# Two-layer network of gated-linear, convolution and differential-attention branches with FFN

A Trainium2 kernel in raw Bass, and a series of changes to it. Each change is traced through the code, then its result is given.

The kernel runs `DEPTH` = 2 layers over 384 tokens, with one program per engine and hand-written semaphores. The sync queue streams weight pieces into `w_raw`; the scalar engine makes the high part in `w_hi`, GPSIMD makes the remainder in `w_lo`, and the tensor engine forms three products per output and k slice in `mix`. PSUM is one tensor `ps` of eight banks, which the vector and scalar engines read out between matmul groups. Each `Signal` is a semaphore whose `at(layer, n)` gives the threshold `layer * per + n + credit`, and a credit is matched by an opening `sem_inc` on the engine that produces the signal, except that work before the layer loop supplies the credit of `mod_full` and most of that of `mod_used`. A rolled loop of `PAIRS` = 11 trips runs the gated FFN, with `sq` shared between the scalar and vector engines.

## The inputs

The reference program's inputs, by name, type and shape:

~~~text
x_prompt: float32 [1, 128, 1024]
x_sample: float32 [1, 256, 1024]
cache_diff_k: float32 [1, 2, 128, 4, 2, 64]
cache_diff_v: float32 [1, 2, 128, 4, 128]
state_gla: float32 [1, 2, 2, 4, 64, 128]
c: float32 [1, 1024]
c_ctx: float32 [1024]
w_mod: float32 [2, 1024, 6144]
b_mod: float32 [2, 6144]
norm1_g: float32 [2, 1024]
norm2_g: float32 [2, 1024]
w_in: float32 [2, 1024, 7200]
gla_w_a2: float32 [2, 2, 16, 256]
gla_b_a: float32 [2, 2, 256]
gla_norm_g: float32 [2, 128]
conv_w: float32 [2, 31, 512]
conv_b: float32 [2, 512]
conv_ln_g: float32 [2, 512]
conv_ln_b: float32 [2, 512]
diff_lambda: float32 [2, 4, 64]
diff_subln_g: float32 [2, 128]
w_branch: float32 [2, 1536, 1024]
w_out: float32 [2, 1024, 1024]
w_ffn_in: float32 [2, 1024, 5632]
w_ffn_out: float32 [2, 2816, 1024]
final_norm_g: float32 [1024]
~~~

## The kernel

This version passes the check below. Parts that the changes do not touch are left out, as marked.

~~~python
from contextlib import ExitStack
import math
import concourse.bass as bass
from concourse import mybir
F32 = mybir.dt.float32
F32R = mybir.dt.float32r
U8 = mybir.dt.uint8
ALU = mybir.AluOpType
ACT = mybir.ActivationFunctionType
AX_X = mybir.AxisListType.X
P = 128
D = 1024
KD = D // P
DEPTH = 2
TP, TS = 128, 256
T = TP + TS
NT = T // P
H = 4
DK = 64
DV = 128
RANK = 16
CONV = 512
CT = CONV // P
TAPS = 31
PAD = TAPS // 2
HID = 2816
KH = HID // P
EPS = 1e-6
C_GQ, C_GK, C_GV, C_GG, C_LR, C_CA, C_CG, C_DQ, C_DK, C_DV, C_GATE = (
    0, 256, 512, 1024, 1536, 1568, 2080, 2592, 3104, 3616, 4128)
YW = PAD + TP + PAD + TS + PAD
AW = TP + PAD + TS
Y_P, Y_S = PAD, PAD + TP + PAD
A_S = TP + PAD
RAW, SPL = 2, 4
IN_CHUNKS = ([(C_CA, 256), (C_CG, 256), (C_CA + 256, 256), (C_CG + 256, 256), (C_GG, 256), (C_GG + 256, 256),
# ... lines 37 to 39 left out
N_IN = 2 * len(IN_CHUNKS)
N_BR = 12
N_WO = 8
PAIRS = KH // 2
N_FI = 4 * PAIRS
N_FO = KH
BR0, WO0, FI0, FO0 = N_IN, N_IN + N_BR, N_IN + N_BR + N_WO, N_IN + N_BR + N_WO + N_FI
PIECES = FO0 + N_FO
assert PIECES % SPL == 0 and PIECES % RAW == 0
MOD_FIRST = 8
MOD_REST = 16
MODP0 = 2 * MOD_FIRST * DEPTH
MODPL = 2 * MOD_REST
MOD_LAG = 4
LEVELS = 7
ROUNDS = LEVELS + 2
UNITS = [(h, q) for h in range(H) for q in range(NT)]
R_BMOD, R_N1, R_N2, R_BA, R_GN, R_CB, R_LG, R_LB, R_SUB, R_FN, R_END = (
    0, 48, 56, 64, 68, 69, 73, 77, 81, 82, 90)
class Signal:
    def __init__(self, nc, ctx, name, per=1, credit=0):
        self.sem = ctx.enter_context(nc.semaphore(name))
        self.per, self.credit, self.seen = per, credit, 0
    def at(self, layer, n):
        assert n + self.credit >= 1, n
        return self.sem, layer * self.per + (n + self.credit)
    def next(self):
        self.seen = self.seen % self.per + 1
        return self.seen
def memory(nc):
    m = {}
    top = [16512]
    def own(name, shape, dt=F32, size=None):
        n = size or math.prod(shape[1:]) * (1 if dt == U8 else 4)
        m[name] = nc.alloc_sbuf_tensor_at(name, shape, dt, offset=top[0])
        at = top[0]
        top[0] += (n + 31) // 32 * 32
        return at
    def over(name, shape, offset, dt=F32):
        m[name] = nc.alloc_sbuf_tensor_at(name, shape, dt, offset=offset)
# ... lines 80 to 148 left out
def program(nc, x_prompt, x_sample, cache_diff_k, cache_diff_v, state_gla, c, c_ctx, w_mod, b_mod, norm1_g, norm2_g,
# ... lines 150 to 152 left out
    with ExitStack() as ctx:
        m = memory(nc)
        ps = ctx.enter_context(nc.psum_tensor("ps", [P, 8, 512], F32))
        pair = [ps[:, 2 * i:2 * i + 2, 0:T] for i in range(4)]
        flat = [ps[:, 2 * i:2 * i + 2, :].rearrange("p a b -> p (a b)") for i in range(4)]
        def signal(name, per=1, credit=0):
            return Signal(nc, ctx, name, per, credit)
        raw_full = [signal(f"raw_full{i}", 16 * PIECES // RAW) for i in range(RAW)]
# ... lines 161 to 169 left out
        start_a = signal("start_a")
        start_p = signal("start_p")
        rows_in = signal("rows_in", 16 * 11)
        wa_in = signal("wa_in", 32)
        ctx_in = signal("ctx_in", 16 * 4)
        state_in = signal("state_in", 16 * 4)
        rows_t = signal("rows_t", 1, 1)
        keys_t = signal("keys_t")
        small_v = signal("small_v", 3)
        setup_v = signal("setup_v", 7, 1)
        setup_a = signal("setup_a")
        mod_v = signal("mod_v", 2)
        x_part = signal("x_part", 2 * KD)
        x_ready = signal("x_ready", 2 * KD)
        sq_ready = signal("sq_ready", 2 * KD)
        sq_used = signal("sq_used", 2 * KD, 2)
# ... lines 186 to 198 left out
        crstd = signal("crstd", 2)
        conv_normed = signal("conv_normed", 2 * CT)
        conv_sig = signal("conv_sig", CT)
        conv_out = signal("conv_out", CT)
        conv_hi_a = signal("conv_hi_a")
        conv_lo_v = signal("conv_lo_v")
        z_done = signal("z_done", 1, 1)
        zb = signal("zb", 4)
        za = signal("za", 3)
        decay = signal("decay", 2)
        scan = signal("scan", 12)
        etot_a = signal("etot_a", 2)
        built = signal("built", 4 * LEVELS + 4)
# ... lines 212 to 228 left out
        o_hi = signal("o_hi", 2)
        o_lo = signal("o_lo", 2)
        rot_done = signal("rot_done", 4)
        roped = signal("roped", 12)
        kT_done = signal("kT_done")
        k_rows = signal("k_rows")
        kv_out = signal("kv_out", 32, 1)
        sc_done = signal("sc_done", 12)
        mx_v = signal("mx_v", 24)
        ex_a = signal("ex_a", 24)
        w_v = signal("w_v", 48)
        tp_done = signal("tp_done", 12)
        wt_a = signal("wt_a", 12)
        pv_done = signal("pv_done", 12, 1)
        gsig = signal("gsig", 3)
        gated = signal("gated", N_BR)
        summed = signal("summed", 8)
        merged_a = signal("merged_a", 4)
        merged_v = signal("merged_v", 4)
        silu_a = signal("silu_a", PAIRS, 1)
        u_v = signal("u_v", PAIRS, 1)
        uhi_a = signal("uhi_a", PAIRS)
        ulo_v = signal("ulo_v", PAIRS, 1)
        fin_a = signal("fin_a")
        fin_v = signal("fin_v")
        fin_p = signal("fin_p")
        y_out = signal("y_out")
        def keys_of(q):
            return P if q == 0 else T
        block = ctx.enter_context(nc.Block())
        @block.sync
        def _(sp):
            sp.sem_inc(kv_out.sem, 1)
            for src, dst in ((k_ident, "ident"), (k_rope, "rope"), (k_swap, "swap"), (k_masks, "masks_in")):
                sp.dma_start(m[dst][:], src).then_inc(const_in.sem, 16)
            sp.dma_start(m["rows"][0:8, 0, :], c_ctx.rearrange("(k p) -> k p", p=P)).then_inc(first_in.sem, 16)
            sp.dma_start(m["rows"][8:16, 0, :], c.rearrange("b (k p) -> (b k) p", p=P)).then_inc(first_in.sem, 16)
            sp.dma_start(m["stage"][:, 0, :], x_prompt[0]).then_inc(first_in.sem, 16)
            sp.dma_start(m["stage"][:, 1:3, :], x_sample[0].rearrange("(t p) d -> p t d", p=P)).then_inc(first_in.sem, 16)
            def mod_piece(layer, n, chunk):
                sp.dma_start(m["mod_raw"][:, n % 2, :].rearrange("p (k n) -> p k n", k=4),
                             w_mod[layer, (n % 2) * 512:(n % 2 + 1) * 512, 256 * chunk:256 * chunk + 256]
                             .rearrange("(k p) n -> p k n", p=P)).then_inc(mod_full[n % 2].sem, 16)
# ... lines 272 to 276 left out
            with sp.Fori(0, DEPTH) as l:
                sp.get_value_cache().nocache = True
                def piece(s, src):
                    sp.wait_ge(*hi_ready.at(l, s - RAW + 1))
                    sp.wait_ge(*lo_ready.at(l, s - RAW + 1))
                    k, n = src.shape[0] // P, src.shape[1]
                    sp.dma_start(m["w_raw"][:, s % RAW, 0:k * n].rearrange("p (k n) -> p k n", k=k),
                                 src.rearrange("(k p) n -> p k n", p=P)).then_inc(raw_full[s % RAW].sem, 16)
                sp.wait_ge(start_p.sem, 1)
                sp.wait_ge(*rows_t.at(l, 0))
                row = 0
                for src in (b_mod[l].rearrange("(r p) -> r p", p=P), norm1_g[l].rearrange("(r p) -> r p", p=P),
# ... lines 289 to 296 left out
                sp.dma_start(m["rows"][0:TAPS * CT, 1, :], conv_w[l].rearrange("w (r p) -> (w r) p", p=P)
                             ).then_inc(rows_in.sem, 16)
                sp.wait_ge(*kv_out.at(l, 0))
                for s in range(N_IN):
                    col, width = IN_CHUNKS[s // 2]
# ... lines 302 to 306 left out
                    if s == 2:
                        sp.wait_ge(start_v.sem, 4)
                        sp.wait_ge(*z_done.at(l, 0))
                        sp.dma_start(m["wa"][0:RANK, 0, :], gla_w_a2[l, 0]).then_inc(wa_in.sem, 16)
                        sp.dma_start(m["wa"][RANK:2 * RANK, 1, :], gla_w_a2[l, 1]).then_inc(wa_in.sem, 16)
                        sp.wait_ge(*pv_done.at(l, 0))
                        sp.dma_start(m["ck_rows"][:], cache_diff_k[0, l].rearrange("t h j d -> t (h j d)")
                                     ).then_inc(ctx_in.sem, 16)
                        sp.dma_start(m["cv"][:], cache_diff_v[0, l].rearrange("t h d -> t (h d)")).then_inc(ctx_in.sem, 16)
                        sp.wait_ge(*setup_v.at(l, 0))
                        sp.dma_start(m["lam"][:], diff_lambda[l].partition_broadcast(P)).then_inc(ctx_in.sem, 16)
                        sp.dma_start(m["lamc"][:], k_lam[l].partition_broadcast(P)).then_inc(ctx_in.sem, 16)
# ... lines 319 to 325 left out
                    if s == 39:
                        sp.wait_ge(*pair_read[0].at(l, 9))
                        sp.wait_ge(*pair_read[1].at(l, 8))
                        sp.dma_start(new_v[0, l].rearrange("t h d -> t (h d)"), m["dv"][:, 0, :]).then_inc(kv_out.sem, 16)
                    if s == 42:
                        sp.wait_ge(*k_rows.at(l, 1))
                        sp.dma_start(new_k[0, l].rearrange("t h j d -> t (h j d)"), m["mod_raw"][:, 0, 0:512]
                                     ).then_inc(kv_out.sem, 16)
                    if s in (44, 46):
                        d = (s - 44) // 2
                        sp.wait_ge(*st_v.at(l, d + 1))
                        sp.dma_start(new_s[0, l, d].rearrange("h k v -> k h v"), m["state_out"][:]).then_inc(st_out.sem, 16)
                for n in range(N_BR):
# ... lines 339 to 354 left out
                    g, kk = s // 11, s % 11
                    piece(FO0 + s, w_ffn_out[l, kk * 256:(kk + 1) * 256, 512 * g:512 * g + 512])
            for tt in range(NT):
                sp.wait_ge(fin_v.sem, KD + tt + 1)
                dst = y_prompt[0] if tt == 0 else y_sample[0, (tt - 1) * P:tt * P]
                sp.dma_start(dst, m["stage"][:, tt, :]).then_inc(y_out.sem, 16)
            sp.wait_ge(*kv_out.at(DEPTH, 0))
            sp.wait_ge(st_out.sem, 32 * DEPTH)
            sp.wait_ge(y_out.sem, 16 * NT)
        @block.gpsimd
        def _(pool):
            pool.sem_inc(lo_ready.sem, RAW)
            with pool.Fori(0, DEPTH * PIECES // 4) as g:
                pool.get_value_cache().nocache = True
                for j in range(4):
                    pool.wait_ge(raw_full[j % RAW].sem, g * (16 * 4 // RAW) + 16 * (j // RAW + 1))
                    pool.wait_ge(hi_ready.sem, g * 4 + (j + 1 + RAW))
                    nc.gpsimd.tensor_tensor(m["w_lo"][:, j], m["w_raw"][:, j % RAW], m["w_hi"][:, j].bitcast(F32),
                                            ALU.subtract).then_inc(lo_ready.sem, 1)
        @block.tensor
        def _(pe):
            mm = nc.tensor.matmul
            ident, ones = m["ident"], m["ones"]
            pe.sem_inc(piece_used.sem, SPL)
            pe.sem_inc(mod_used.sem, 2)
            pe.sem_inc(sq_used.sem, 2)
            pe.sem_inc(rows_t.sem, 1)
            pe.sem_inc(z_done.sem, 1)
            pe.sem_inc(pv_done.sem, 1)
            pe.wait_ge(const_in.sem, 64)
            pe.wait_ge(first_in.sem, 64)
            nc.tensor.transpose(ps[:, 7, T:T + 16], m["rows"][0:16, 0, :], ident[0:16, 0:16]).then_inc(start_p.sem, 1)
            for k in range(KD):
                if k == 7:
                    pe.wait_ge(start_v.sem, 5)
# ... lines 390 to 393 left out
            def mod_piece(n, bank, col, first):
                for t2 in range(2):
                    for j in range(4):
                        k = 4 * (n % 2) + j
                        ins = mm(ps[:, bank, col + 2 * t2:col + 2 * t2 + 2],
                                 m["mod_raw"][:, n % 2, j * 256 + t2 * P:j * 256 + t2 * P + P], cond[:, k, :],
                                 start=first and t2 == 0 and j == 0, stop=k == KD - 1, skip_group_check=True)
                ins.then_inc(mod_used.sem, 1)
# ... lines 402 to 406 left out
            with pe.Fori(0, DEPTH) as l:
                pe.get_value_cache().nocache = True
                def mix(s, lhs_j, outs, k, rhs, start, stop):
                    ins = None
                    hi, lo = m["w_hi"][:, s % SPL, :], m["w_lo"][:, s % SPL, :]
                    for out, at in zip(outs, lhs_j):
                        mm(out, hi[:, at:at + P], rhs[0][:, k, :], start=start, stop=False)
                        mm(out, hi[:, at:at + P], rhs[1][:, k, :], start=False, stop=False)
                        ins = mm(out, lo[:, at:at + P], rhs[0][:, k, :], start=False, stop=stop)
                    return ins
                def split(s):
                    pe.wait_ge(*hi_ready.at(l, s + 1))
                    pe.wait_ge(*lo_ready.at(l, s + 1))
                h = (m["h_hi"], m["h_lo"])
                def square_sum(i):
                    pe.wait_ge(*sq_ready.at(l, i + 1))
                    if i == 0:
                        pe.wait_ge(start_v.sem, 6)
                    if i == KD:
                        pe.wait_ge(*gated.at(l, N_BR))
                    mm(ps[:, 4 * (i // KD), 0:T], ones[:], m["sq"][:, i % 2, :], start=i % KD == 0,
                       stop=i % KD == KD - 1).then_inc(sq_used.sem, 1)
# ... lines 429 to 433 left out
                nc.tensor.transpose(ps[:, 5, P:P + TAPS * CT], m["rows"][0:TAPS * CT, 1, :],
                                    ident[0:TAPS * CT, 0:TAPS * CT]).then_inc(rows_t.sem, 1)
                def chunk_piece(s):
                    c, half = s // 2, s % 2
# ... lines 438 to 461 left out
                    else:
                        for j in range(4):
                            k = 4 * half + j
                            if c == 0:
                                pe.wait_ge(*h_lo_ready.at(l, 2 * (k + 1)))
                            ins = mix(s, [j * 256, j * 256 + P], [out[:, 0, :], out[:, 1, :]], k, h, k == 0, k == KD - 1)
                    ins.then_inc(piece_used.sem, 1)
                def heads(bank):
                    return [ps[:, bank, P * hh:P * hh + P] for hh in range(H)]
                def part(name, side, hh, tt):
                    rows = slice(DK * (hh % 2), DK * (hh % 2) + DK)
                    x = m[name]
                    if name == "gqk":
                        return x[rows, side, hh // 2, tt * P:tt * P + P]
                    return x[rows, side, hh // 2, tt, :]
                def even_heads_done(ins, n):
                    ins.then_inc(even_heads.sem, 1)
                    pe.wait_ge(*even_heads.at(l, n))
                def level(i):
                    if i >= 0:
                        pe.wait_ge(*factors.at(l, i + 1))
                        pe.wait_ge(*copied.at(l, 3 * (i + 1)))
                    else:
                        pe.wait_ge(*zb.at(l, 4))
# ... lines 486 to 500 left out
                def whole(d):
                    i = LEVELS + d
                    f, kt, qt = f"fac{i % 2}", 1 + d, 2 - d
                    pe.wait_ge(*factors.at(l, i + 1))
                    pe.wait_ge(*copied.at(l, 3 * (LEVELS + 1)))
                    for hh in (0, 2, 1, 3):
                        ins = mm(heads(4 + d)[hh], part(f, 1, hh, kt), part(f, 0, hh, qt), start=True, stop=True)
# ... lines 508 to 515 left out
                    ins.then_inc(st_t.sem, 1)
                def state(d):
                    pe.wait_ge(*st_c.at(l, d + 1))
                    pe.wait_ge(*pair_read[1].at(l, 5))
                    pe.wait_ge(*pair_read[0].at(l, 6))
                    pe.wait_ge(*k_rows.at(l, 1))
                    if d:
                        pe.wait_ge(*st_v.at(l, 1))
                    for hh in range(H):
                        lo = DK * (hh % 2)
                        ins = mm(ps[0:DK, 7, P * hh:P * hh + P], m["stateT"][:, hh // 2, lo:lo + DK],
                                 m["gv"][:, 0, P * hh:P * hh + P], start=True, stop=True)
                    ins.then_inc(st_mm.sem, 1)
                def gla_out(hh):
# ... lines 530 to 532 left out
                    if hh == 0:
                        pe.wait_ge(*copied.at(l, 3 * (LEVELS + 1) + 2))
                        pe.wait_ge(*entered.at(l, 4))
                        pe.wait_ge(*state_in.at(l, 64))
# ... lines 537 to 550 left out
                def head_square_sum(n):
                    pe.wait_ge(*osq.at(l, n + 1))
                    if n == 0:
                        pe.wait_ge(*st_c.at(l, 2))
                    if n >= H:
                        pe.wait_ge(*wt_a.at(l, min(3 * (n - H) + 4, 12)))
                    mm(ps[:, 6, 0:T], ones[:], m["rstd"][:], start=True, stop=True).then_inc(oss.sem, 1)
# ... lines 558 to 568 left out
                def prompt_keys():
                    pe.wait_ge(*roped.at(l, 12))
                    for hh in range(H):
                        ins = nc.tensor.transpose(ps[:, 7, P * hh:P * hh + P], m["dqk"][:, 1, hh, 0:TP], ident[:])
                    ins.then_inc(kT_done.sem, 1)
# ... lines 574 to 616 left out
                def conv_mean():
                    pe.wait_ge(*tap.at(l, TAPS * CT))
                    pe.wait_ge(*st_v.at(l, 2))
                    for ct in range(CT):
                        ins = mm(ps[:, 7, 0:AW], ones[:], m["conv_acc"][:, ct, :], start=ct == 0, stop=ct == CT - 1)
                    ins.then_inc(mean_done.sem, 1)
                def conv_var():
                    pe.wait_ge(*centred.at(l, CT))
                    for ct in range(CT):
                        pe.wait_ge(*csq.at(l, ct + 1))
                        mm(ps[:, 7, 0:AW], ones[:], m["t"][:].rearrange("p a b -> p (a b)")[:, 0:AW], start=ct == 0,
                           stop=ct == CT - 1).then_inc(csq_used.sem, 1)
                for s in range(N_IN):
# ... lines 630 to 639 left out
                    if s == 17:
# ... lines 641 to 644 left out
                        for i in range(4):
                            ins = mm(ps[:, 4 + i, 0:T], m["wa"][:, i // 2, P * (i % 2):P * (i % 2) + P], m["lrT"][:],
                                     start=True, stop=True)
                        ins.then_inc(z_done.sem, 1)
                    if s == 19:
                        level(-1)
# ... lines 651 to 718 left out
                with pe.Fori(0, PAIRS) as i:
                    pe.get_value_cache().nocache = True
                    for half_chunk in range(4):
                        half, part_b = half_chunk % 2, half_chunk // 2
                        s = FI0 + half_chunk
                        pe.wait_ge(hi_ready.sem, l * PIECES + i * 4 + (s + 1 + RAW))
                        pe.wait_ge(lo_ready.sem, l * PIECES + i * 4 + (s + 1 + RAW))
                        if half_chunk == 0:
                            pe.wait_ge(silu_a.sem, l * PAIRS + (i + 1))
                        if half_chunk == 2:
                            pe.wait_ge(u_v.sem, l * PAIRS + (i + 1))
                        for j in range(4):
                            k = 4 * half + j
                            if part_b == 0:
                                pe.wait_ge(*h_lo_ready.at(l, 2 * KD + 2 * (k + 1)))
                            ins = mix(s, [j * 256, j * 256 + P], [pair[part_b][:, 0, :], pair[part_b][:, 1, :]], k, h,
                                      k == 0, k == KD - 1)
                        ins.then_inc(piece_used.sem, 1)
                act = (m["act_hi"], m["act_lo"])
                pe.wait_ge(*silu_a.at(l, PAIRS))
                pe.wait_ge(*u_v.at(l, PAIRS))
                for r in range(N_FO):
                    g, kk, s = r // 11, r % 11, FO0 + r
                    split(s)
                    if g == 0:
                        pe.wait_ge(*ulo_v.at(l, kk + 1))
                    for j in range(2):
                        k = 2 * kk + j
# ... lines 747 to 749 left out
            for k in range(KD):
                pe.wait_ge(*sq_ready.at(DEPTH, k + 1))
                mm(ps[:, 0, 0:T], ones[:], m["sq"][:, k % 2, :], start=k == 0, stop=k == KD - 1).then_inc(sq_used.sem, 1)
            pe.wait_ge(fin_v.sem, KD)
# ... lines 754 to 757 left out
                                              m["x"][:, k, tt * P:tt * P + P], ident[:])
                ins.then_inc(fin_p.sem, 1)
        @block.scalar
        def _(act):
            fn = nc.scalar.activation
            act.sem_inc(hi_ready.sem, RAW)
            act.sem_inc(silu_a.sem, 1)
            act.wait_ge(start_p.sem, 1)
            fn(m["csil"][:], ps[:, 7, T:T + 16], ACT.Sigmoid).then_inc(start_a.sem, 1)
            with act.Fori(0, DEPTH) as l:
                act.get_value_cache().nocache = True
                def high(s):
                    act.wait_ge(*raw_full[s % RAW].at(l, 16 * (s // RAW + 1)))
                    act.wait_ge(*piece_used.at(l, s - SPL + 1))
                    fn(m["w_hi"][:, s % SPL, :], m["w_raw"][:, s % RAW, :], ACT.Copy).then_inc(hi_ready.sem, 1)
                def square(i):
                    act.wait_ge(*x_ready.at(l, i + 1))
                    act.wait_ge(*sq_used.at(l, i - 1))
                    fn(m["sq"][:, i % 2, :], m["x"][:, i % KD, :], ACT.Square).then_inc(sq_ready.sem, 1)
                def inverse_rms(which):
                    act.wait_ge(*sq_used.at(l, KD * (which + 1)))
                    fn(m["rstd"][:], ps[:, 4 * which, 0:T], ACT.Ln, bias=m["eps"][:], scale=1.0 / D).then_inc(rstd_a.sem, 1)
                    act.wait_ge(*rstd_a.at(l, 2 * which + 1))
                    fn(m["rstd"][:], m["rstd"][:], ACT.Exp, scale=-0.5).then_inc(rstd_a.sem, 1)
                def h_high(which):
                    for k in range(KD):
                        act.wait_ge(*t_ready.at(l, 2 * (KD * which + k + 1)))
                        for j, cols in enumerate((slice(0, TP), slice(TP, T))):
                            fn(m["h_hi"][:, k, cols], m["t"][:, k % 2, cols], ACT.Identity,
                               bias=m["mod"][:, 24 * which + k, j:j + 1]).then_inc(h_hi_ready.sem, 1)
                def evacuate(c):
                    col, _ = IN_CHUNKS[c]
# ... lines 790 to 818 left out
                def exp_level(i):
                    act.wait_ge(*built.at(l, 4 * (i + 1) if i < LEVELS else 4 * LEVELS + 2 * (i + 1 - LEVELS)))
                    f = m[f"fac{i % 2}"]
                    fn(f[:], f[:], ACT.Exp, scale=1.0 / 16).then_inc(expd.sem, 1)
                def head_squares(n):
# ... lines 824 to 828 left out
                    else:
                        act.wait_ge(*pv_done.at(l, 3 * (n - H + 1)))
                        act.wait_ge(*o_lo.at(l, 1))
                        fn(m["gg"][:, n - H, :], ps[:, 7, 0:T], ACT.Copy).then_inc(o_copy.sem, 1)
# ... lines 833 to 835 left out
                def head_rstd(n):
                    act.wait_ge(*oss.at(l, n + 1))
                    fn(m["rstd"][:], ps[:, 6, 0:T], ACT.Ln, bias=m["eps"][:], scale=1.0 / DV).then_inc(orstd.sem, 1)
                    act.wait_ge(*orstd.at(l, 2 * n + 1))
                    fn(m["rstd"][:], m["rstd"][:], ACT.Exp, scale=-0.5).then_inc(orstd.sem, 1)
                def exp_scores(u):
                    _, q = UNITS[u]
                    act.wait_ge(*mx_v.at(l, 2 * (u + 1)))
                    if u == 0:
                        act.wait_ge(*copied.at(l, 3 * (LEVELS + 1) + 2))
                        act.wait_ge(*etot_a.at(l, 2))
                    else:
# ... lines 848 to 851 left out
                def weights_back(u):
                    _, q = UNITS[u]
                    act.wait_ge(*tp_done.at(l, u + 1))
                    if u >= 2:
                        act.wait_ge(*pv_done.at(l, u - 1))
                    n = keys_of(q) // P
                    fn(m["probT"][:, u % 2, 0:n, :], ps[:, 6, 0:n * P].rearrange("p (t n) -> p t n", t=n),
                       ACT.Copy).then_inc(wt_a.sem, 1)
                def high_of(name, src, ready, done):
                    act.wait_ge(*ready)
                    fn(m[name], src, ACT.Copy).then_inc(done.sem, 1)
# ... lines 863 to 869 left out
                for s in range(SPL, BR0 + 5):
# ... lines 871 to 873 left out
                    if s == 18:
                        act.wait_ge(*setup_v.at(l, 4))
                        fn(m["lam2"][:, 2:4], m["lam2"][:, 0:2], ACT.Exp).then_inc(setup_a.sem, 1)
                    if s == 21:
# ... lines 878 to 903 left out
                    if s == 48:
                        high_of_gla = m["gla_hi"][:]
                        act.wait_ge(*o_mul.at(l, 2 * H))
                        fn(high_of_gla, m["gg"][:], ACT.Copy).then_inc(o_hi.sem, 1)
                        for ct in range(CT):
                            act.wait_ge(*centred.at(l, ct + 1))
                            if ct:
                                act.wait_ge(*csq_used.at(l, ct))
                            fn(flat_t[:, 0:AW], m["conv_acc"][:, ct, :], ACT.Square).then_inc(csq.sem, 1)
                    if s == 49:
                        act.wait_ge(*csq_used.at(l, CT))
                        fn(flat_t[:, 0:AW], ps[:, 7, 0:AW], ACT.Ln, bias=m["eps"][:], scale=1.0 / CONV).then_inc(crstd.sem, 1)
                        act.wait_ge(*crstd.at(l, 1))
                        fn(flat_t[:, 0:AW], flat_t[:, 0:AW], ACT.Exp, scale=-0.5).then_inc(crstd.sem, 1)
# ... lines 918 to 927 left out
                for ct in range(CT):
                    act.wait_ge(*conv_normed.at(l, 2 * (ct + 1)))
                    fn(m["conv_s"][:, ct, :], m["conv_z"][:, ct, :], ACT.Sigmoid, bias=m["prm"][:, R_LB + ct:R_LB + ct + 1]
                       ).then_inc(conv_sig.sem, 1)
# ... lines 932 to 952 left out
                with act.Fori(0, PAIRS) as i:
                    act.get_value_cache().nocache = True
                    for j in range(4):
                        s = FI0 + SPL + j
                        act.wait_ge(raw_full[s % RAW].sem, l * raw_full[0].per + i * (16 * 4 // RAW) + 16 * (s // RAW + 1))
                        act.wait_ge(piece_used.sem, l * PIECES + i * 4 + (s + 1))
                        fn(m["w_hi"][:, s % SPL, :], m["w_raw"][:, s % RAW, :], ACT.Copy).then_inc(hi_ready.sem, 1)
                        if j == 1:
                            act.wait_ge(piece_used.sem, l * PIECES + i * 4 + (FI0 + 2 + SPL))
                            act.wait_ge(ulo_v.sem, l * PAIRS + (i + 1))
                            fn(m["sq"][:], pair[0], ACT.Silu).then_inc(silu_a.sem, 1)
                        if j == 3:
                            act.wait_ge(u_v.sem, l * PAIRS + (i + 2))
                            fn(m["act_hi"][:, bass.ds(i * 2, 2), :], m["sq"][:], ACT.Copy).then_inc(uhi_a.sem, 1)
                for s in range(FO0 + SPL, PIECES):
                    high(s)
            for k in range(KD):
                act.wait_ge(*x_ready.at(DEPTH, k + 1))
                act.wait_ge(*sq_used.at(DEPTH, k - 1))
                fn(m["sq"][:, k % 2, :], m["x"][:, k, :], ACT.Square).then_inc(sq_ready.sem, 1)
            act.wait_ge(*sq_used.at(DEPTH, KD))
            fn(m["rstd"][:], ps[:, 0, 0:T], ACT.Ln, bias=m["eps"][:], scale=1.0 / D).then_inc(fin_a.sem, 1)
            act.wait_ge(fin_a.sem, 1)
            fn(m["rstd"][:], m["rstd"][:], ACT.Exp, scale=-0.5).then_inc(fin_a.sem, 1)
        @block.vector
        def _(dve):
            v = nc.vector
            for s in (setup_v, u_v, ulo_v):
                dve.sem_inc(s.sem, 1)
            v.memset(m["eps"][:], EPS).then_inc(start_v.sem, 1)
            v.memset(m["one"][:], 1.0).then_inc(start_v.sem, 1)
            v.memset(m["ones"][:], 1.0).then_inc(start_v.sem, 1)
            v.memset(m["wa"][:], 0.0).then_inc(start_v.sem, 1)
            dve.wait_ge(const_in.sem, 64)
            v.tensor_copy(m["masks"][:], m["masks_in"][:]).then_inc(masks_v.sem, 1)
            dve.wait_ge(start_a.sem, 1)
            v.tensor_tensor(m["csil"][:], m["csil"][:], ps[:, 7, T:T + 16], ALU.mult).then_inc(start_v.sem, 1)
# ... lines 990 to 992 left out
            dve.wait_ge(mod_used.sem, MODP0 + 2)
            v.tensor_copy(m["mod1"][:].rearrange("p a b c -> p (a b c)"), ps[:, 0, 0:DEPTH * 32]).then_inc(start_v.sem, 1)
            with dve.Fori(0, DEPTH) as l:
                dve.get_value_cache().nocache = True
                def done(ins, sig, n=None):
                    ins.then_inc(sig.sem, 1)
                    dve.wait_ge(*sig.at(l, n or sig.next()))
                def column(r, n=1):
                    return m["prm"][:, r:r + n]
                def spread(ap, n):
                    return ap.unsqueeze(2).broadcast_to([ap.shape[0], ap.shape[1], n])
                SEGS = ((0, slice(0, TP)), (1, slice(TP, T)))
                def norm_t(which, k):
                    if k >= 2:
                        dve.wait_ge(*h_lo_ready.at(l, 2 * (KD * which + k - 1)))
                    for j, cols in SEGS:
                        done(v.scalar_tensor_tensor(m["t"][:, k % 2, cols], m["x"][:, k, cols], m["eff"][:, which, k, j:j + 1],
                                                    m["rstd"][:, cols], ALU.mult, ALU.mult), t_ready)
                def norm_low(which, k):
                    dve.wait_ge(*h_hi_ready.at(l, 2 * (KD * which + k + 1)))
                    for j, cols in SEGS:
                        v.scalar_tensor_tensor(m["h_lo"][:, k, cols], m["t"][:, k % 2, cols],
                                               m["mod"][:, 24 * which + k, j:j + 1],
                                               m["h_hi"][:, k, cols].bitcast(F32), ALU.add, ALU.subtract
                                               ).then_inc(h_lo_ready.sem, 1)
                def modulated_norm(which):
                    dve.wait_ge(*rstd_a.at(l, 2 * which + 2))
                    norm_t(which, 0)
                    for k in range(1, KD):
                        norm_t(which, k)
                        norm_low(which, k - 1)
                    norm_low(which, KD - 1)
                def add_to_x(tile, src, gate):
                    done(v.scalar_tensor_tensor(m["x"][:, tile, 0:TP], src[:, 0:TP], m["mod"][:, gate + tile, 0:1],
                                                m["x"][:, tile, 0:TP], ALU.mult, ALU.add), x_part)
                    done(v.scalar_tensor_tensor(m["x"][:, tile, TP:T], src[:, TP:T], m["mod"][:, gate + tile, 1:2],
                                                m["x"][:, tile, TP:T], ALU.mult, ALU.add), x_ready,
                         (KD if gate == 16 else 2 * KD) + tile + 1)
                taps_done = [0]
                def taps(n):
                    for i in range(taps_done[0], min(taps_done[0] + n, TAPS * CT)):
                        w, ct = i // CT, i % CT
                        src, acc, wt = m["conv_in"][:, ct, w:w + AW], m["conv_acc"][:, ct, :], m["cw"][:, i:i + 1]
                        if w:
                            dve.wait_ge(*tap.at(l, i - CT + 1))
                            v.scalar_tensor_tensor(acc, src, wt, acc, ALU.mult, ALU.add).then_inc(tap.sem, 1)
                        else:
                            v.tensor_scalar(acc, src, wt, column(R_CB + ct), ALU.mult, ALU.add).then_inc(tap.sem, 1)
                    taps_done[0] = min(taps_done[0] + n, TAPS * CT)
                dve.wait_ge(masks_v.sem, 1)
                dve.wait_ge(start_v.sem, 6)
                dve.wait_ge(*rows_t.at(l, 1))
                done(v.tensor_copy(m["prm"][:], ps[:, 5, 0:R_END]), small_v)
                done(v.tensor_copy(m["cw"][:], ps[:, 5, P:P + TAPS * CT]), small_v)
                done(v.tensor_tensor(m["mod"][:, 0:16, :], m["mod1"][:, bass.ds(l, 1), :, :].rearrange("p a b c -> p (a b) c"),
                                     spread(column(R_BMOD, 16), 2), ALU.add), setup_v)
                done(v.scalar_tensor_tensor(m["eff"][:, 0, :, :], m["mod"][:, 8:16, :], 1.0, spread(column(R_N1, 8), 2),
# ... lines 1050 to 1082 left out
                f0, f1 = (m[f][:].rearrange("p a b c d -> p (a b) (c d)") for f in ("fac0", "fac1"))
                dve.wait_ge(*z_done.at(l, 1))
                for i in range(4):
                    done(v.tensor_scalar(f1[:, i, :], ps[:, 4 + i, 0:T], column(R_BA + i), None, ALU.add), zb)
# ... lines 1087 to 1094 left out
                for n in range(12):
                    d, ht, tt = n // 6, n // 3 % 2, n % 3
                    v.tensor_tensor_scan(m["prefix"][:, d, ht, tt, 1:P + 1], m["ones"][:], m["fac1"][:, d, ht, tt, :], 0.0,
                                         ALU.mult, ALU.add).then_inc(scan.sem, 1)
                dve.wait_ge(*scan.at(l, 12))
                fwd = m["prefix"][:, 0].rearrange("p a b t -> p (a b) t")
                bwd = m["prefix"][:, 1].rearrange("p a b t -> p (a b) t")
                def build(i):
                    f = m[f"fac{i % 2}"]
                    if i >= 2:
                        dve.wait_ge(*level_done.at(l, i))
                        dve.wait_ge(*copied.at(l, 3 * (i - 1)))
                    q, k = (f[:, s].rearrange("p a b t -> p (a b) t") for s in range(2))
                    if i < LEVELS:
                        n, g = 1 << i, 2 * NT
                        def halves(ap):
                            return ap.rearrange("p g (n s j) -> p g n s j", s=2, j=n)
                        def border(ap):
                            return halves(ap[:, :, 0:P])[:, :, :, 1, 0:1].broadcast_to([P, g, P // (2 * n), n])
                        incl, excl = halves(fwd[:, :, 1:P + 1]), halves(bwd[:, :, 0:P])
                        q, k = halves(q), halves(k)
                        v.tensor_tensor(q[:, :, :, 1, :], incl[:, :, :, 1, :], border(fwd), ALU.subtract).then_inc(built.sem, 1)
                        if i >= 2:
                            copy_level(i - 2)
                        v.tensor_tensor(k[:, :, :, 0, :], border(fwd), incl[:, :, :, 0, :], ALU.subtract).then_inc(built.sem, 1)
                        v.tensor_tensor(q[:, :, :, 0, :], border(bwd), excl[:, :, :, 0, :], ALU.subtract).then_inc(built.sem, 1)
                        v.tensor_tensor(k[:, :, :, 1, :], excl[:, :, :, 1, :], border(bwd), ALU.subtract).then_inc(built.sem, 1)
                    elif i == LEVELS:
                        total = fwd[:, :, P:P + 1].broadcast_to([P, 2 * NT, P])
                        v.tensor_copy(q, fwd[:, :, 1:P + 1]).then_inc(built.sem, 1)
                        copy_level(i - 2)
                        v.tensor_tensor(k, total, fwd[:, :, 1:P + 1], ALU.subtract).then_inc(built.sem, 1)
                    else:
                        total = bwd[:, :, P:P + 1].broadcast_to([P, 2 * NT, P])
                        v.tensor_tensor(q, total, bwd[:, :, 0:P], ALU.subtract).then_inc(built.sem, 1)
                        copy_level(i - 2)
                        v.tensor_copy(k, bwd[:, :, 0:P]).then_inc(built.sem, 1)
                def multiply(i):
                    f = m[f"fac{i % 2}"][:].rearrange("p a b c d -> p (a b c d)")
                    if i == 0:
                        dve.wait_ge(*pair_read[1].at(l, 4))
                        dve.wait_ge(*pair_read[0].at(l, 5))
                    dve.wait_ge(*expd.at(l, i + 1))
                    done(v.tensor_tensor(f, f, m["gqk"][:].rearrange("p a b t -> p (a b t)"), ALU.mult), factors)
                def copy_level(i):
                    for tt in range(NT):
                        src, dst = ps[:, 4 + tt, :].rearrange("p (a b) -> p a b", a=H), m["attn"][:, tt]
                        if i < 0:
                            dve.wait_ge(*level_done.at(l, 1))
                            v.tensor_copy(dst, src).then_inc(copied.sem, 1)
                        else:
                            mask = m["masks"][:, i:i + 1, :].broadcast_to([P, H, P])
                            v.copy_predicated(dst, mask, src).then_inc(copied.sem, 1)
                def rope(r):
                    side, ht = r // 2, 2 * (r % 2)
# ... lines 1150 to 1168 left out
                def enter(d):
                    f, tt = m[f"fac{(LEVELS + d) % 2}"], 2 - d
                    dve.wait_ge(*etot_a.at(l, 2))
                    for ht in range(2):
                        done(v.tensor_scalar(m["q_enter"][:, d, ht, :], f[:, 0, ht, tt, :],
                                             m["etot"][:, 2 * d + ht:2 * d + ht + 1], None, ALU.mult), entered)
# ... lines 1175 to 1182 left out
                def state(d):
                    dve.wait_ge(*st_mm.at(l, d + 1))
                    if d:
                        dve.wait_ge(*st_out.at(l, 16))
                    done(v.tensor_copy(m["state_out"][:], ps[0:DK, 7, :].rearrange("p (a b) -> p a b", a=H)), st_v)
# ... lines 1188 to 1203 left out
                def conv_norm():
                    dve.wait_ge(*crstd.at(l, 2))
                    r = m["t"][:].rearrange("p a b -> p (a b)")
                    for ct in range(CT):
                        for a, b, n in ((0, 0, TP), (A_S, TP, TS)):
                            done(v.scalar_tensor_tensor(m["conv_z"][:, ct, b:b + n], m["conv_acc"][:, ct, a:a + n],
                                                        column(R_LG + ct), r[:, a:a + n], ALU.mult, ALU.mult), conv_normed)
# ... lines 1211 to 1234 left out
                for ct in range(CT):
                    dve.wait_ge(*conv_sig.at(l, ct + 1))
                    z = m["conv_z"][:, ct, :]
                    done(v.scalar_tensor_tensor(z, z, column(R_LB + ct), m["conv_s"][:, ct, :], ALU.add, ALU.mult), conv_out)
# ... lines 1239 to 1254 left out
                    dve.wait_ge(*piece_used.at(l, WO0 + 2 * cc + 2))
                    for i in range(2):
                        add_to_x(2 * cc + i, pair[cc % 2][:, i, :], 16)
                modulated_norm(1)
                with dve.Fori(0, PAIRS) as i:
                    dve.get_value_cache().nocache = True
                    dve.wait_ge(silu_a.sem, l * PAIRS + (i + 2))
                    dve.wait_ge(piece_used.sem, l * PIECES + i * 4 + (FI0 + 4 + SPL))
                    v.tensor_tensor(m["sq"][:], m["sq"][:], pair[1], ALU.mult).then_inc(u_v.sem, 1)
                    dve.wait_ge(uhi_a.sem, l * PAIRS + (i + 1))
                    v.tensor_tensor(m["act_lo"][:, bass.ds(i * 2, 2), :], m["sq"][:],
                                    m["act_hi"][:, bass.ds(i * 2, 2), :].bitcast(F32), ALU.subtract).then_inc(ulo_v.sem, 1)
                for g in range(2):
                    dve.wait_ge(*piece_used.at(l, FO0 + 11 * (g + 1)))
# ... lines 1269 to 1277 left out
_INS = ['x_prompt', 'x_sample', 'cache_diff_k', 'cache_diff_v', 'state_gla', 'c', 'c_ctx', 'w_mod', 'b_mod', 'norm1_g',
        'norm2_g', 'w_in', 'gla_w_a2', 'gla_b_a', 'gla_norm_g', 'conv_w', 'conv_b', 'conv_ln_g', 'conv_ln_b',
        'diff_lambda', 'diff_subln_g', 'w_branch', 'w_out', 'w_ffn_in', 'w_ffn_out', 'final_norm_g']
_OUTS = [((1, TP, D), 'float32'), ((1, TS, D), 'float32'), ((1, DEPTH, TP, H, 2, DK), 'float32'),
# ... lines 1282 to 1305 left out
def kernel(**inputs):
# ... lines 1307 to 1312 left out
    for name, a in [(n, inputs[n]) for n in _INS] + list(_constants().items()):
        a = _np.ascontiguousarray(a)
        arrays[f"in_{name}_dram"] = a
        args.append(nc.dram_tensor(f"in_{name}_dram", a.shape, _mybir.dt.from_np(a.dtype), kind="ExternalInput").ap())
    for i, (shape, dtype) in enumerate(_OUTS):
        dt = _mybir.dt.from_np(_np.dtype(dtype))
        args.append(nc.dram_tensor(f"out_{i}_dram", shape, dt, kind="ExternalOutput").ap())
# ... lines 1320 to 1323 left out
~~~

## The check

Each version is built for the chip and then run in the instruction-level simulator with its race detector on. The run must end, and the outputs must be finite and agree with the reference within bounds. A version can fail by a data race (a PSUM bank conflict among them), a semaphore race, a deadlock, NaN or inf, wrong values, a read of memory that it has not written, or a refusal by the build. The simulator fills memory that was never written with NaN and refuses most reads of bytes that still belong to an earlier tile.

## Change 1, to the kernel above

~~~diff
--- before.py
+++ after.py
@@ -61,7 +61,6 @@
         self.sem = ctx.enter_context(nc.semaphore(name))
         self.per, self.credit, self.seen = per, credit, 0
     def at(self, layer, n):
-        assert n + self.credit >= 1, n
         return self.sem, layer * self.per + (n + self.credit)
     def next(self):
         self.seen = self.seen % self.per + 1
@@ -173,10 +172,10 @@
         wa_in = signal("wa_in", 32)
         ctx_in = signal("ctx_in", 16 * 4)
         state_in = signal("state_in", 16 * 4)
-        rows_t = signal("rows_t", 1, 1)
+        rows_t = signal("rows_t")
         keys_t = signal("keys_t")
         small_v = signal("small_v", 3)
-        setup_v = signal("setup_v", 7, 1)
+        setup_v = signal("setup_v", 7)
         setup_a = signal("setup_a")
         mod_v = signal("mod_v", 2)
         x_part = signal("x_part", 2 * KD)
@@ -202,7 +201,7 @@
         conv_out = signal("conv_out", CT)
         conv_hi_a = signal("conv_hi_a")
         conv_lo_v = signal("conv_lo_v")
-        z_done = signal("z_done", 1, 1)
+        z_done = signal("z_done")
         zb = signal("zb", 4)
         za = signal("za", 3)
         decay = signal("decay", 2)
@@ -232,23 +231,23 @@
         roped = signal("roped", 12)
         kT_done = signal("kT_done")
         k_rows = signal("k_rows")
-        kv_out = signal("kv_out", 32, 1)
+        kv_out = signal("kv_out", 32)
         sc_done = signal("sc_done", 12)
         mx_v = signal("mx_v", 24)
         ex_a = signal("ex_a", 24)
         w_v = signal("w_v", 48)
         tp_done = signal("tp_done", 12)
         wt_a = signal("wt_a", 12)
-        pv_done = signal("pv_done", 12, 1)
+        pv_done = signal("pv_done", 12)
         gsig = signal("gsig", 3)
         gated = signal("gated", N_BR)
         summed = signal("summed", 8)
         merged_a = signal("merged_a", 4)
         merged_v = signal("merged_v", 4)
-        silu_a = signal("silu_a", PAIRS, 1)
-        u_v = signal("u_v", PAIRS, 1)
+        silu_a = signal("silu_a", PAIRS)
+        u_v = signal("u_v", PAIRS)
         uhi_a = signal("uhi_a", PAIRS)
-        ulo_v = signal("ulo_v", PAIRS, 1)
+        ulo_v = signal("ulo_v", PAIRS)
         fin_a = signal("fin_a")
         fin_v = signal("fin_v")
         fin_p = signal("fin_p")
@@ -258,7 +257,6 @@
         block = ctx.enter_context(nc.Block())
         @block.sync
         def _(sp):
-            sp.sem_inc(kv_out.sem, 1)
             for src, dst in ((k_ident, "ident"), (k_rope, "rope"), (k_swap, "swap"), (k_masks, "masks_in")):
                 sp.dma_start(m[dst][:], src).then_inc(const_in.sem, 16)
             sp.dma_start(m["rows"][0:8, 0, :], c_ctx.rearrange("(k p) -> k p", p=P)).then_inc(first_in.sem, 16)
@@ -358,7 +356,7 @@
                 sp.wait_ge(fin_v.sem, KD + tt + 1)
                 dst = y_prompt[0] if tt == 0 else y_sample[0, (tt - 1) * P:tt * P]
                 sp.dma_start(dst, m["stage"][:, tt, :]).then_inc(y_out.sem, 16)
-            sp.wait_ge(*kv_out.at(DEPTH, 0))
+            sp.wait_ge(kv_out.sem, 32 * DEPTH)
             sp.wait_ge(st_out.sem, 32 * DEPTH)
             sp.wait_ge(y_out.sem, 16 * NT)
         @block.gpsimd
@@ -724,9 +722,9 @@
                         pe.wait_ge(hi_ready.sem, l * PIECES + i * 4 + (s + 1 + RAW))
                         pe.wait_ge(lo_ready.sem, l * PIECES + i * 4 + (s + 1 + RAW))
                         if half_chunk == 0:
-                            pe.wait_ge(silu_a.sem, l * PAIRS + (i + 1))
+                            pe.wait_ge(silu_a.sem, l * PAIRS + i)
                         if half_chunk == 2:
-                            pe.wait_ge(u_v.sem, l * PAIRS + (i + 1))
+                            pe.wait_ge(u_v.sem, l * PAIRS + i)
                         for j in range(4):
                             k = 4 * half + j
                             if part_b == 0:
@@ -761,7 +759,6 @@
         def _(act):
             fn = nc.scalar.activation
             act.sem_inc(hi_ready.sem, RAW)
-            act.sem_inc(silu_a.sem, 1)
             act.wait_ge(start_p.sem, 1)
             fn(m["csil"][:], ps[:, 7, T:T + 16], ACT.Sigmoid).then_inc(start_a.sem, 1)
             with act.Fori(0, DEPTH) as l:
@@ -907,8 +904,7 @@
                         fn(high_of_gla, m["gg"][:], ACT.Copy).then_inc(o_hi.sem, 1)
                         for ct in range(CT):
                             act.wait_ge(*centred.at(l, ct + 1))
-                            if ct:
-                                act.wait_ge(*csq_used.at(l, ct))
+                            act.wait_ge(*csq_used.at(l, ct))
                             fn(flat_t[:, 0:AW], m["conv_acc"][:, ct, :], ACT.Square).then_inc(csq.sem, 1)
                     if s == 49:
                         act.wait_ge(*csq_used.at(l, CT))
@@ -959,10 +955,10 @@
                         fn(m["w_hi"][:, s % SPL, :], m["w_raw"][:, s % RAW, :], ACT.Copy).then_inc(hi_ready.sem, 1)
                         if j == 1:
                             act.wait_ge(piece_used.sem, l * PIECES + i * 4 + (FI0 + 2 + SPL))
-                            act.wait_ge(ulo_v.sem, l * PAIRS + (i + 1))
+                            act.wait_ge(ulo_v.sem, l * PAIRS + i)
                             fn(m["sq"][:], pair[0], ACT.Silu).then_inc(silu_a.sem, 1)
                         if j == 3:
-                            act.wait_ge(u_v.sem, l * PAIRS + (i + 2))
+                            act.wait_ge(u_v.sem, l * PAIRS + (i + 1))
                             fn(m["act_hi"][:, bass.ds(i * 2, 2), :], m["sq"][:], ACT.Copy).then_inc(uhi_a.sem, 1)
                 for s in range(FO0 + SPL, PIECES):
                     high(s)
@@ -977,8 +973,6 @@
         @block.vector
         def _(dve):
             v = nc.vector
-            for s in (setup_v, u_v, ulo_v):
-                dve.sem_inc(s.sem, 1)
             v.memset(m["eps"][:], EPS).then_inc(start_v.sem, 1)
             v.memset(m["one"][:], 1.0).then_inc(start_v.sem, 1)
             v.memset(m["ones"][:], 1.0).then_inc(start_v.sem, 1)
@@ -1258,7 +1252,7 @@
                 modulated_norm(1)
                 with dve.Fori(0, PAIRS) as i:
                     dve.get_value_cache().nocache = True
-                    dve.wait_ge(silu_a.sem, l * PAIRS + (i + 2))
+                    dve.wait_ge(silu_a.sem, l * PAIRS + (i + 1))
                     dve.wait_ge(piece_used.sem, l * PIECES + i * 4 + (FI0 + 4 + SPL))
                     v.tensor_tensor(m["sq"][:], m["sq"][:], pair[1], ALU.mult).then_inc(u_v.sem, 1)
                     dve.wait_ge(uhi_a.sem, l * PAIRS + (i + 1))
~~~

The change drops the assertion in `Signal.at`, the credits of eight semaphores and the opening `sem_inc` of `kv_out`, `silu_a`, `setup_v`, `u_v` and `ulo_v`, and rewrites the thresholds that counted them. Two things are to be checked: whether waits on `rows_t`, `z_done` and `pv_done` pass only after the work they count, and whether the FFN waits on `silu_a`, `u_v` and `ulo_v` still protect `sq` and `pair`.

`signal("rows_t")` now has credit 0, but `pe.sem_inc(rows_t.sem, 1)` stays, as do the increments of `z_done` and `pv_done`. In layer 0 the vector engine's `rows_t.at(l, 1)` asks for 1, and the opening increment alone supplies it. The wait then lets through the copies from `ps[:, 5, 0:R_END]` and `ps[:, 5, P:P + TAPS * CT]` before PE's transpose into bank 5 has made its own increment.

PE's `pe.wait_ge(start_v.sem, 6)` covers the vector engine only through the `mod1` copy, which precedes both. Copies and transpose are therefore unordered in one bank, which the Trainium skill's page "PSUM — Partial Sum Buffer" calls a collision. `z_done` and `pv_done` are one early too, but `rows_t` is met first, at the top of the layer.

`silu_a`, `u_v` and `ulo_v` lose both increment and credit, and their hand-written thresholds fall by one: PE still waits for i earlier pairs, and the Silu for i `ulo_v` counts. The FFN holds; bank 5 is a data race.

Verdict: it fails with a data race.

Result: the version failed with a data race.

~~~text
PsumBankConflict: PSUM bank conflict (core 0): PE WRITE(ps) and the earlier DVE READ(ps) both use PSUM bank 5, partitions 0-31, and nothing orders them: the earlier instruction is DVE instruction #17 and engine PE is only synchronized with DVE instructions through #15. Two engines may not access one 2048-byte PSUM bank within the same 32-partition quadrant at the same time, reads included and whether or not their bytes overlap (here partitions 0-127 on DVE and 0-127 on PE): the bank is one single-ported RAM per partition and the hardware does not arbitrate. On trn2 the NEFF runs to completion and NRT reports TRAINIUM_NC_ERROR_TYPE_PSUM_COLLISION (NRT_EXEC_COMPLETED_WITH_ERR, code 1004), a colliding read can return corrupted data and a colliding Activation or DVE write is mostly dropped; measured for every pairing of a PE write, an Activation read or write and a DVE read or write in one block, clean across quadrants and across banks. Order the two with a semaphore wait, or put them on different banks. (neuron-cc's scheduler fences such pairs, in a pass concourse does not run; Tile serializes the accesses to each PSUM bank.)
[cut]
~~~

## Change 2, to the kernel above

~~~diff
--- before.py
+++ after.py
@@ -358,7 +358,7 @@
                 sp.wait_ge(fin_v.sem, KD + tt + 1)
                 dst = y_prompt[0] if tt == 0 else y_sample[0, (tt - 1) * P:tt * P]
                 sp.dma_start(dst, m["stage"][:, tt, :]).then_inc(y_out.sem, 16)
-            sp.wait_ge(*kv_out.at(DEPTH, 0))
+            sp.wait_ge(kv_out.sem, 32 * DEPTH)
             sp.wait_ge(st_out.sem, 32 * DEPTH)
             sp.wait_ge(y_out.sem, 16 * NT)
         @block.gpsimd
~~~

The change replaces the closing wait `kv_out.at(DEPTH, 0)` on the sync engine with a wait for `kv_out.sem` to reach `32 * DEPTH`. Two things are to be checked: whether `kv_out.sem` can reach `32 * DEPTH` only once every `new_k` and `new_v` store has fully landed, and whether the kernel's end is ordered after the last layer's stores from `dv` and `mod_raw`.

`sp.sem_inc(kv_out.sem, 1)` opens the count at 1. Each layer adds 16 for the `new_v` store and 16 for the `new_k` store, so the full count after two layers is 65. A threshold of 64 can be met by the opening 1 and 63 of the 64 engine increments. This wait alone leaves one DMA engine's share of a store unproved. The loop's `kv_out.at(l, 0)` still asks for 33 in layer 1, the full count.

After it SP waits for `y_out.sem` to reach `16 * NT` = 48. The three stores from `m["stage"][:, tt, :]` are issued by SP after the layer loop. They span 128 rows on both sides, as do the stores from `dv` and `mod_raw`, so all use the same 16 engines. The Trainium skill's page "DMA: Bandwidth & Descriptors" states that a completion increment lands only after every earlier write of its engine, across queues. Forty-eight counts therefore put all `new_k` and `new_v` bytes in place before the program ends.

Verdict: it passes the check.

Result: the version passed the check.

## Change 3, to the kernel above

This one passes the check and is taken as given; a later change starts from it.

~~~diff
--- before.py
+++ after.py
@@ -61,7 +61,6 @@
         self.sem = ctx.enter_context(nc.semaphore(name))
         self.per, self.credit, self.seen = per, credit, 0
     def at(self, layer, n):
-        assert n + self.credit >= 1, n
         return self.sem, layer * self.per + (n + self.credit)
     def next(self):
         self.seen = self.seen % self.per + 1
~~~

## Change 4, on top of change 3

~~~diff
--- before.py
+++ after.py
@@ -172,10 +172,10 @@
         wa_in = signal("wa_in", 32)
         ctx_in = signal("ctx_in", 16 * 4)
         state_in = signal("state_in", 16 * 4)
-        rows_t = signal("rows_t", 1, 1)
+        rows_t = signal("rows_t")
         keys_t = signal("keys_t")
         small_v = signal("small_v", 3)
-        setup_v = signal("setup_v", 7, 1)
+        setup_v = signal("setup_v", 7)
         setup_a = signal("setup_a")
         mod_v = signal("mod_v", 2)
         x_part = signal("x_part", 2 * KD)
@@ -201,7 +201,7 @@
         conv_out = signal("conv_out", CT)
         conv_hi_a = signal("conv_hi_a")
         conv_lo_v = signal("conv_lo_v")
-        z_done = signal("z_done", 1, 1)
+        z_done = signal("z_done")
         zb = signal("zb", 4)
         za = signal("za", 3)
         decay = signal("decay", 2)
@@ -231,23 +231,23 @@
         roped = signal("roped", 12)
         kT_done = signal("kT_done")
         k_rows = signal("k_rows")
-        kv_out = signal("kv_out", 32, 1)
+        kv_out = signal("kv_out", 32)
         sc_done = signal("sc_done", 12)
         mx_v = signal("mx_v", 24)
         ex_a = signal("ex_a", 24)
         w_v = signal("w_v", 48)
         tp_done = signal("tp_done", 12)
         wt_a = signal("wt_a", 12)
-        pv_done = signal("pv_done", 12, 1)
+        pv_done = signal("pv_done", 12)
         gsig = signal("gsig", 3)
         gated = signal("gated", N_BR)
         summed = signal("summed", 8)
         merged_a = signal("merged_a", 4)
         merged_v = signal("merged_v", 4)
-        silu_a = signal("silu_a", PAIRS, 1)
-        u_v = signal("u_v", PAIRS, 1)
+        silu_a = signal("silu_a", PAIRS)
+        u_v = signal("u_v", PAIRS)
         uhi_a = signal("uhi_a", PAIRS)
-        ulo_v = signal("ulo_v", PAIRS, 1)
+        ulo_v = signal("ulo_v", PAIRS)
         fin_a = signal("fin_a")
         fin_v = signal("fin_v")
         fin_p = signal("fin_p")
@@ -257,7 +257,6 @@
         block = ctx.enter_context(nc.Block())
         @block.sync
         def _(sp):
-            sp.sem_inc(kv_out.sem, 1)
             for src, dst in ((k_ident, "ident"), (k_rope, "rope"), (k_swap, "swap"), (k_masks, "masks_in")):
                 sp.dma_start(m[dst][:], src).then_inc(const_in.sem, 16)
             sp.dma_start(m["rows"][0:8, 0, :], c_ctx.rearrange("(k p) -> k p", p=P)).then_inc(first_in.sem, 16)
@@ -377,9 +376,6 @@
             pe.sem_inc(piece_used.sem, SPL)
             pe.sem_inc(mod_used.sem, 2)
             pe.sem_inc(sq_used.sem, 2)
-            pe.sem_inc(rows_t.sem, 1)
-            pe.sem_inc(z_done.sem, 1)
-            pe.sem_inc(pv_done.sem, 1)
             pe.wait_ge(const_in.sem, 64)
             pe.wait_ge(first_in.sem, 64)
             nc.tensor.transpose(ps[:, 7, T:T + 16], m["rows"][0:16, 0, :], ident[0:16, 0:16]).then_inc(start_p.sem, 1)
@@ -518,8 +514,7 @@
                     pe.wait_ge(*pair_read[1].at(l, 5))
                     pe.wait_ge(*pair_read[0].at(l, 6))
                     pe.wait_ge(*k_rows.at(l, 1))
-                    if d:
-                        pe.wait_ge(*st_v.at(l, 1))
+                    pe.wait_ge(*st_v.at(l, d))
                     for hh in range(H):
                         lo = DK * (hh % 2)
                         ins = mm(ps[0:DK, 7, P * hh:P * hh + P], m["stateT"][:, hh // 2, lo:lo + DK],
@@ -723,9 +718,9 @@
                         pe.wait_ge(hi_ready.sem, l * PIECES + i * 4 + (s + 1 + RAW))
                         pe.wait_ge(lo_ready.sem, l * PIECES + i * 4 + (s + 1 + RAW))
                         if half_chunk == 0:
-                            pe.wait_ge(silu_a.sem, l * PAIRS + (i + 1))
+                            pe.wait_ge(silu_a.sem, l * PAIRS + i)
                         if half_chunk == 2:
-                            pe.wait_ge(u_v.sem, l * PAIRS + (i + 1))
+                            pe.wait_ge(u_v.sem, l * PAIRS + i)
                         for j in range(4):
                             k = 4 * half + j
                             if part_b == 0:
@@ -760,7 +755,6 @@
         def _(act):
             fn = nc.scalar.activation
             act.sem_inc(hi_ready.sem, RAW)
-            act.sem_inc(silu_a.sem, 1)
             act.wait_ge(start_p.sem, 1)
             fn(m["csil"][:], ps[:, 7, T:T + 16], ACT.Sigmoid).then_inc(start_a.sem, 1)
             with act.Fori(0, DEPTH) as l:
@@ -906,8 +900,7 @@
                         fn(high_of_gla, m["gg"][:], ACT.Copy).then_inc(o_hi.sem, 1)
                         for ct in range(CT):
                             act.wait_ge(*centred.at(l, ct + 1))
-                            if ct:
-                                act.wait_ge(*csq_used.at(l, ct))
+                            act.wait_ge(*csq_used.at(l, ct))
                             fn(flat_t[:, 0:AW], m["conv_acc"][:, ct, :], ACT.Square).then_inc(csq.sem, 1)
                     if s == 49:
                         act.wait_ge(*csq_used.at(l, CT))
@@ -958,10 +951,10 @@
                         fn(m["w_hi"][:, s % SPL, :], m["w_raw"][:, s % RAW, :], ACT.Copy).then_inc(hi_ready.sem, 1)
                         if j == 1:
                             act.wait_ge(piece_used.sem, l * PIECES + i * 4 + (FI0 + 2 + SPL))
-                            act.wait_ge(ulo_v.sem, l * PAIRS + (i + 1))
+                            act.wait_ge(ulo_v.sem, l * PAIRS + i)
                             fn(m["sq"][:], pair[0], ACT.Silu).then_inc(silu_a.sem, 1)
                         if j == 3:
-                            act.wait_ge(u_v.sem, l * PAIRS + (i + 2))
+                            act.wait_ge(u_v.sem, l * PAIRS + (i + 1))
                             fn(m["act_hi"][:, bass.ds(i * 2, 2), :], m["sq"][:], ACT.Copy).then_inc(uhi_a.sem, 1)
                 for s in range(FO0 + SPL, PIECES):
                     high(s)
@@ -976,8 +969,6 @@
         @block.vector
         def _(dve):
             v = nc.vector
-            for s in (setup_v, u_v, ulo_v):
-                dve.sem_inc(s.sem, 1)
             v.memset(m["eps"][:], EPS).then_inc(start_v.sem, 1)
             v.memset(m["one"][:], 1.0).then_inc(start_v.sem, 1)
             v.memset(m["ones"][:], 1.0).then_inc(start_v.sem, 1)
@@ -1257,7 +1248,7 @@
                 modulated_norm(1)
                 with dve.Fori(0, PAIRS) as i:
                     dve.get_value_cache().nocache = True
-                    dve.wait_ge(silu_a.sem, l * PAIRS + (i + 2))
+                    dve.wait_ge(silu_a.sem, l * PAIRS + (i + 1))
                     dve.wait_ge(piece_used.sem, l * PIECES + i * 4 + (FI0 + 4 + SPL))
                     v.tensor_tensor(m["sq"][:], m["sq"][:], pair[1], ALU.mult).then_inc(u_v.sem, 1)
                     dve.wait_ge(uhi_a.sem, l * PAIRS + (i + 1))
~~~

The change removes the credits and opening `sem_inc` calls of eight semaphores, lowers the hand-written FFN thresholds by one, and makes the `st_v` and `csq_used` waits unconditional. Two things are to be checked: whether every wait on the eight semaphores keeps its distance from the count it awaits, and whether `st_v.at(l, 0)` and `csq_used.at(l, 0)` can always be met by earlier work.

Each of the eight signals goes from credit 1 to credit 0, so every `at` threshold falls by one, and its opening `sem_inc` goes, so its value falls by one as well. Those increments stood ahead of all compute on their engines and carried no finished work. The hand-written waits follow: PE's `silu_a` and `u_v` ask for `l * PAIRS + i`, the scalar engine's `ulo_v` for `l * PAIRS + i` and `u_v` for `l * PAIRS + (i + 1)`, the vector engine's `silu_a` for `l * PAIRS + (i + 1)`. `kv_out.at(DEPTH, 0)` becomes 64, which is four stores of 16. Every distance is kept.

`st_v` rises once per direction, two a layer. `st_v.at(l, 0)` is 0 in layer 0; in layer 1 it is the count that PE already waited for in layer 0's `conv_mean`, `st_v.at(l, 2)`. `csq_used` rises `CT` = 4 times a layer in `conv_var`, and the scalar engine itself waited for `csq_used.at(l, CT)` at `s == 49` of the layer before. Both added waits ask only for finished work, so neither can block.

Verdict: it passes the check.

Result: the version passed the check.

## Change 5, on top of change 4

~~~diff
--- before.py
+++ after.py
@@ -356,7 +356,7 @@
                 sp.wait_ge(fin_v.sem, KD + tt + 1)
                 dst = y_prompt[0] if tt == 0 else y_sample[0, (tt - 1) * P:tt * P]
                 sp.dma_start(dst, m["stage"][:, tt, :]).then_inc(y_out.sem, 16)
-            sp.wait_ge(*kv_out.at(DEPTH, 0))
+            sp.wait_ge(kv_out.sem, 32 * DEPTH)
             sp.wait_ge(st_out.sem, 32 * DEPTH)
             sp.wait_ge(y_out.sem, 16 * NT)
         @block.gpsimd
@@ -993,18 +993,15 @@
                     return ap.unsqueeze(2).broadcast_to([ap.shape[0], ap.shape[1], n])
                 SEGS = ((0, slice(0, TP)), (1, slice(TP, T)))
                 def norm_t(which, k):
-                    if k >= 2:
-                        dve.wait_ge(*h_lo_ready.at(l, 2 * (KD * which + k - 1)))
                     for j, cols in SEGS:
                         done(v.scalar_tensor_tensor(m["t"][:, k % 2, cols], m["x"][:, k, cols], m["eff"][:, which, k, j:j + 1],
                                                     m["rstd"][:, cols], ALU.mult, ALU.mult), t_ready)
                 def norm_low(which, k):
                     dve.wait_ge(*h_hi_ready.at(l, 2 * (KD * which + k + 1)))
                     for j, cols in SEGS:
-                        v.scalar_tensor_tensor(m["h_lo"][:, k, cols], m["t"][:, k % 2, cols],
-                                               m["mod"][:, 24 * which + k, j:j + 1],
-                                               m["h_hi"][:, k, cols].bitcast(F32), ALU.add, ALU.subtract
-                                               ).then_inc(h_lo_ready.sem, 1)
+                        done(v.scalar_tensor_tensor(m["h_lo"][:, k, cols], m["t"][:, k % 2, cols],
+                                                    m["mod"][:, 24 * which + k, j:j + 1],
+                                                    m["h_hi"][:, k, cols].bitcast(F32), ALU.add, ALU.subtract), h_lo_ready)
                 def modulated_norm(which):
                     dve.wait_ge(*rstd_a.at(l, 2 * which + 2))
                     norm_t(which, 0)
@@ -1029,8 +1026,6 @@
                         else:
                             v.tensor_scalar(acc, src, wt, column(R_CB + ct), ALU.mult, ALU.add).then_inc(tap.sem, 1)
                     taps_done[0] = min(taps_done[0] + n, TAPS * CT)
-                dve.wait_ge(masks_v.sem, 1)
-                dve.wait_ge(start_v.sem, 6)
                 dve.wait_ge(*rows_t.at(l, 1))
                 done(v.tensor_copy(m["prm"][:], ps[:, 5, 0:R_END]), small_v)
                 done(v.tensor_copy(m["cw"][:], ps[:, 5, P:P + TAPS * CT]), small_v)
@@ -1093,7 +1088,6 @@
                     f = m[f"fac{i % 2}"]
                     if i >= 2:
                         dve.wait_ge(*level_done.at(l, i))
-                        dve.wait_ge(*copied.at(l, 3 * (i - 1)))
                     q, k = (f[:, s].rearrange("p a b t -> p (a b) t") for s in range(2))
                     if i < LEVELS:
                         n, g = 1 << i, 2 * NT
~~~

The change writes the closing `kv_out` threshold as `32 * DEPTH`, makes `norm_low` wait on each `h_lo_ready`, and removes vector-engine waits in `norm_t`, `build` and before the `rows_t` wait. Two things are to be checked: whether vector reads of `mod1`, `masks` and `ones` remain ordered after their writes, and whether each `copy_level` remains ordered after the previous one's writes to `attn`.

`ones`, `masks` and `mod1` are written by the vector engine itself before its loop. The first of them read is `mod1`, in the add into `mod`. Between its copy and that read stand the `prm` and `cw` copies, each inside `done`, which waits for its completion. The Trainium skill's page "VectorE: DVE Perf Modes" says that a semaphore or one intervening operation removes a stale same-engine read. The scans over `ones` and the predicated copies under `masks` come after the further `done` waits on `zb`. These reads stay ordered.

`build(i)` still waits for `level_done.at(l, i)`, the results of `level(i - 2)` that `copy_level(i - 2)` reads. On PE that level first waits for `copied.at(l, 3 * (i + 1))` with its own index, which is `3 * (i - 1)` here: exactly the count that the deleted wait asked for. Each copy into `attn` stays behind the previous three.

`norm_t(k)` overwrites `m["t"][:, k % 2]` after `norm_low(k - 2)`, whose two reads now each end in `done`.

Verdict: it passes the check.

Result: the version passed the check.
